# A change to a kernel

A Trainium2 kernel in Tile. Each change is traced through the code before it is run; then its result is given, and at the end why.

## The inputs

From the reference program:

~~~python
D_MODEL = 1024
BATCH = 1
SEQ = 256
DEPTH = 2
N_MIXERS = 2
N_LRU = (DEPTH + 1) // 2
N_FOX = DEPTH // 2
D_RNN = D_MODEL
LRU_BLOCKS = 16
LRU_BLOCK_DIM = D_RNN // LRU_BLOCKS
CONV_WIDTH = 4
LRU_C = 8.0
N_HEADS = 16
HEAD_DIM = D_MODEL // N_HEADS
Q_BLOCK = 128
D_FF = 4 * D_MODEL
EPS = 1e-6
NEG_INF = -1e30
DEPTH_2 = 1
SB_WIDTH = D_MODEL // 2
SB_HEAD_DIM = 64
SB_HEADS = SB_WIDTH // SB_HEAD_DIM
SB_BLOCK = 128
HGRN_WIDTH = D_MODEL // 2
HGRN_HEAD_DIM = 128
HGRN_HEADS = HGRN_WIDTH // HGRN_HEAD_DIM
HGRN_CHUNK = 64
N_EXPERTS = 32
TOP_K = 4
D_FF_2 = D_MODEL
SWIGLU_ALPHA = 1.702
SWIGLU_LIMIT = 7.0
EXPERT_BLOCK = 128
DEEPNORM_ALPHA = (2 * DEPTH_2) ** 0.25
DEEPNORM_BETA = (8 * DEPTH_2) ** -0.25
LN_EPS = 1e-5
RMS_EPS = 1e-6
IN_SPLITS = (SB_WIDTH, SB_WIDTH, SB_WIDTH, HGRN_WIDTH, HGRN_WIDTH, HGRN_WIDTH, HGRN_WIDTH, D_MODEL, D_MODEL)
IN_WIDTH = sum(IN_SPLITS)
_drawn_inputs = setup_inputs
def setup_inputs(seed=0):
    out = dict(first_inputs(seed))
    for name, value in second_inputs(seed + 1).items():
        if name != "x":
            out[name + "_2"] = value
    return out
def setup_inputs(seed=0):
    import zlib
    import numpy as np
    out = dict(_drawn_inputs(seed))
    spreads = {}
    factors = {'mix_norm': 3.349,
     'lru_b_r': 3.881,
     'lru_b_i': 2.952,
     'fox_q_gain': 8.0,
     'fox_k_gain': 7.45,
     'hgrn_lb_logits_2': 28.173,
     'hgrn_norm_g_2': 29.556,
     'router_b_2': 16.643,
     'expert_b_up_2': 26.175,
     'expert_b_down_2': 8.0,
     'ln2_b_2': 2.738}
    for name, (base, spread) in spreads.items():
        noise = np.random.default_rng([zlib.crc32(name.encode()), seed]).standard_normal(out[name].shape)
        drawn = base * np.exp(spread * noise) if base else spread * noise
        out[name] = __import__('jax').numpy.asarray(drawn.astype(out[name].dtype))
    for name, factor in factors.items():
        out[name] = (out[name] * factor).astype(out[name].dtype)
    return out
~~~

## The kernel

This version passes the check below. Parts that the changes do not touch are left out, as marked.

~~~python
from contextlib import ExitStack
import numpy as np
import concourse.bass as bass
import concourse.tile as tile
from concourse import mybir
from concourse._compat import with_exitstack
F32 = mybir.dt.float32
F32R = mybir.dt.float32r
BF = mybir.dt.bfloat16
I32 = mybir.dt.int32
U32 = mybir.dt.uint32
U8 = mybir.dt.uint8
# ... lines 13 to 17 left out
D = 1024
KT = 8
S = 256
DFF = 4096
NE = 32
EPS = 1e-6
LN_EPS = 1e-5
ALPHA = 2.0 ** 0.25
NEG = -1e30
LEVELS = [128, 64, 32, 16, 8, 4, 2, 1]
SLOTS = 64
NA, NF, NG = 5, 4, 2
TAKEN = 118
WIDE = {12: 2}
MIX_ORDER = [2048, 1536, 3072, 0, 512, 1024, 3584, 4096, 4608, 2560, 5120]
def rank_of_position():
    rest = iter(range(2 + len(WIDE), NE))
    return [0, 1] + [WIDE[p] if p in WIDE else next(rest) for p in range(2, NE)]
def phases():
    out, left = [], None
    for p in range(NE):
        if p in WIDE and left is not None:
            out.append(("D", left))
            left = None
        out.append(("U", p))
        if left is not None:
            out.append(("D", left))
        left = p
        if p in WIDE:
            out.append(("D", p))
            left = None
    return out + [("D", left)]
PHASES = phases()
# ... lines 51 to 55 left out
def vector_rows(i):
    rows = {
        "mix_norm": i["mix_norm"], "conv_w": i["lru_conv_w"], "conv_b": i["lru_conv_b"], "b_r": i["lru_b_r"],
        "b_i": i["lru_b_i"], "lam": i["lru_lambda"], "mlp_norm": i["mlp_norm"], "norm_g": i["hgrn_norm_g_2"],
        "ln1_gp": in_pairs(i["ln1_g_2"]), "ln1_bp": in_pairs(i["ln1_b_2"]),
        "lb": i["hgrn_lb_logits_2"], "ln1_g": i["ln1_g_2"], "ln1_b": i["ln1_b_2"],
        "q_gain": np.tile(i["fox_q_gain"], 2), "k_gain": np.tile(i["fox_k_gain"], 2),
    }
    rows = {n: np.asarray(a).reshape(-1, 128) for n, a in rows.items()}
    n = 0
    for name, a in rows.items():
        VROWS[name] = n
        n += a.shape[0]
    return np.concatenate(list(rows.values()))
# ... lines 70 to 73 left out
def shape_constants():
# ... lines 75 to 82 left out
    f["slots"] = np.broadcast_to(1 + np.arange(128), (128, 128))
# ... lines 84 to 95 left out
    f["first"] = block & (i[:, None] % NE == 0)
# ... lines 97 to 112 left out
    return {"cf": np.ascontiguousarray(cf), "cb": bfc, "um": um, "fx": fox.astype(np.float32), "ident": np.eye(128, dtype=np.float32)}
shape_constants()
@with_exitstack
def fused(ctx: ExitStack, tc: tile.TileContext, d, out, dbg=None):
# ... lines 117 to 122 left out
    consts = ctx.enter_context(tc.tile_pool(name="consts", bufs=1))
# ... lines 124 to 127 left out
    class Part:
        def __init__(self, k, n):
            self.ap = area[:, k * 2048:(k + n) * 2048]
        def tile(self, shape, dtype, tag=None, name=None):
            assert shape == [128, self.ap.shape[1]] and dtype == F32
            return self.ap
    parts_A = [Part(0, 2), Part(3, 2), Part(2, 1)]
    singles_A = [Part(k, 1) for k in range(4)]
    def mm(name="mm"):
        return ps.tile([128, 512], F32, tag="mm", name=name)
    def acc(name="acc"):
        return pa.tile([128, 1024], F32, tag="acc", name=name)
    x = xpool.tile([128, 2, D], F32, name="x")
    xf = x.rearrange("p a (k t) -> p (a k) t", t=S)
    ident = consts.tile([128, 128], F32, name="ident")
# ... lines 143 to 145 left out
    ncd = CF["slots"][0]
# ... lines 147 to 151 left out
    def C(name, rows=128):
        o, w = CF[name]
        return cd[:rows, o:o + w] if o < ncd else cf[:rows, o - ncd:o - ncd + w]
# ... lines 155 to 172 left out
    def small_consts(cp):
        pool.dma_start(bf_row, d["fox_b_f"].to_broadcast([128, 16]))
# ... lines 175 to 183 left out
    def log_sigmoid(pl, z, rows, n, tag, aside=False):
        t = [pl.tile([128, n], F32, tag=f"{tag}{i}", name=f"{tag}{i}", bufs=1)[:rows] for i in range(4)]
# ... lines 186 to 218 left out
    def rsqrt(pl, v, shape, tag, bufs=2):
        y = pl.tile(shape, F32, tag=tag + "y", name=tag + "y", bufs=bufs)
        t = pl.tile(shape, F32, tag=tag + "t", name=tag + "t", bufs=bufs)
# ... lines 222 to 227 left out
    def norm_chain(pl, st, mv, tag, bias=True):
        q = pl.tile([128, 5], F32, name=f"{tag}q", bufs=1)
# ... lines 230 to 256 left out
                if next(g, gens) is gens:
                    gens.remove(g)
    def split(dst_h, dst_l, src):
        act.copy(dst_h, src)
# ... lines 261 to 267 stand in the diff
    def load_chunk(pl, key, e, j):
        two = pl in paired
        r = pl.tile([128, 4096 if two else 2048], F32, tag="raw", name="raw")
        if j < KT:
            ap = rows_by(w_up[e, j // 2 * 256:j // 2 * 256 + 256, :], e, 2)
            parts = [(0, ap if two else ap[:, j % 2:j % 2 + 1])]
        else:
# ... lines 275 to 277 left out
            if key == NE - 1 and m == 1:
                ap = parts[0][1]
                n = 4 if two else 2
                parts = [(k * D, ap[:, k:k + 1]) for k in range(n)] if not two else \
                    [(0, ap[:, 0:2])] + [(k * D, ap[:, k:k + 1]) for k in (2, 3)]
# ... lines 283 to 285 left out
        for k in range(2 if two else 1):
            chunk_of[key, j + k] = r[:, k * 2048:(k + 1) * 2048]
        return 2 if two else 1
    def fill(*first_ones):
        for i, pl in first_ones:
            pos, j = ORDER[i]
            load_chunk(pl, pos, pos, j)
# ... lines 293 to 299 stand in the diff
            if j == 0 and pos >= 2:
                e = sp.value_load(ids[0:1, pos:pos + 1], min_val=0, max_val=NE - 1)
                expert_of[pos] = ds(e, 1)
            stream["next"] += load_chunk(pl, pos, pos if pos < 2 else expert_of[pos], j)
# ... lines 304 to 336 left out
    def split_to(h):
        while state["split"] <= min(h, 2 * len(plan) - 1):
# ... lines 339 to 350 left out
            for q in (slice(0, 512), slice(512, 1024)) if i == 0 else (slice(0, 1024),):
                copy, sub = [e[n % len(e)] for e in state["share"]]
                if copy == "d":
                    dve.tensor_copy(wh[:, q], src[:, q])
                else:
                    act.copy(wh[:, q], src[:, q])
                lows.append((i, pool if sub == "p" else dve, wl[:, q], src[:, q], wh[:, q].bitcast(F32)))
# ... lines 358 to 378 left out
    def cols_of(w, c0):
        return [(w[r:r + 512, c0:c0 + 512].rearrange("(k p) c -> p k c", p=128), 4) for r in range(0, D, 512)]
    def rows_of(w, r0, rows):
        return [(w[r:r + 256, :].rearrange("(k p) c -> p k c", p=128), 2) for r in range(r0, r0 + rows, 256)]
# ... lines 383 to 388 left out
    def row_weights(w, r0, rows):
        return Weights(rows_of(w, r0, rows))
    def make_plan():
        w = d["lru_w_in"][0]
        for c0 in (D, D + 512, 0, 512):
            plan.extend(cols_of(w, c0))
        n = len(plan)
        plan.extend(rows_of(d["lru_w_out"][0], 0, D))
        whole.extend(range(n, len(plan)))
        for layer in range(2):
            w1, w2 = d["mlp_w1"][layer], d["mlp_w2"][layer]
            plan.extend(cols_of(w1, 0))
            for g in range(8):
                if g < 7:
                    plan.extend(cols_of(w1, (g + 1) * 512))
                plan.extend(rows_of(w2, g * 512, 512))
            if layer == 0:
                w = d["fox_w_in"][0]
                for g in range(6):
                    if g < 4:
                        for j in range(3):
                            plan.extend(quarter_of(w, j * D + g * 256))
                    if g >= 2:
                        plan.extend(rows_of(d["fox_w_out"][0], 256 * (g - 2), 256))
        for c0 in MIX_ORDER:
            plan.extend(cols_of(d["w_in_2"][0], c0))
        for n in ("w_branch_sb_2", "w_branch_hgrn_2"):
            for g in range(2):
                plan.extend(branch_of(d[n][0], g))
        plan.extend(rows_of(d["w_out_2"][0], 0, D))
    make_plan()
    def three(out_ap, lh, ll, rh, rl, first, last):
        pe.matmul(out_ap, lh, rh, start=first, stop=False, skip_group_check=True)
# ... lines 422 to 452 left out
    def accum(a, w, aH, aL, steps, first):
        for n, (i, k) in enumerate(steps):
            wh, wl = w[i]
            for f in range(KT):
                s = slice(f * 128, (f + 1) * 128)
                three(a[f // 2][:, f % 2], wh[:, s], wl[:, s], aH[:, k, :], aL[:, k, :],
                      first and n == 0 and f % 2 == 0, False)
    def last_banks(a, w, aH, aL, steps, fresh=False):
        split_to(w.half(steps[-1][0]) + 2)
        def bank(b):
            for n, (i, k) in enumerate(steps):
                wh, wl = w.held(i)
                for f in (2 * b, 2 * b + 1):
                    s = slice(f * 128, (f + 1) * 128)
# ... lines 467 to 470 left out
    def operand(bank, scale_col, at=4, rows=True):
        hH = hpool.tile([128, KT, S], F32R, tag="hH", name="hH")
        hL = hpool.tile([128, KT, S], F32R, tag="hL", name="hL")
        if scale_col is not None:
            sums = mp.tile([128, 2, S], F32, name="sums", bufs=1)
        def high(b):
            two = slice(2 * b, 2 * b + 2)
            if scale_col is None:
                act.copy(hH[:, two], xf[:, two])
# ... lines 480 to 482 left out
        def low(b):
            two = slice(2 * b, 2 * b + 2)
# ... lines 485 to 490 left out
        def square(b):
            if scale_col is None:
                return
            sq = sums if b == 0 else mp.tile([128, 2, S], F32, name="sq", bufs=2)
# ... lines 495 to 499 left out
            if b == 3:
                pool.tensor_add(sums[:, 0], sums[:, 0], sums[:, 1])
                dve.tensor_add(sq[:, 0], sq[:, 0], sq[:, 1])
                dve.tensor_add(sums[:, 0], sums[:, 0], sq[:, 0])
            elif b:
                (dve if bank is None and b == 2 else pool).tensor_add(sums, sums, sq)
# ... lines 506 to 528 left out
        def scales():
            p = mm("pss")
            for t in range(2):
                pe.matmul(p[:, t:t + 1], sums[:, 0, t * 128:(t + 1) * 128], ones[:, 0:1],
                          start=(t == 0), stop=True, skip_group_check=True)
            run(norm_scale(p[:, 0:2], rs, rows))
        state["pending"].append((at, scales))
        return hH, hL, rs
    def norm_scale(ss, rs, rows):
# ... lines 538 to 541 left out
        rs.append(y)
        col = [slice(t, t + 1) for t in range(2)]
        dve.tensor_scalar(v, ss, 1.0 / D, EPS, op0=OP.mult, op1=OP.add)
# ... lines 545 to 555 left out
        if rows:
            dg = npool.tile([128, 2, 128], F32, name="dg", tag="junk", bufs=1)
            rs.append(dg)
            for t in range(2):
                dve.tensor_scalar_mul(dg[:, t], ident, y[:, t:t + 1])
# ... lines 561 to 576 left out
    mp = mlp_pool.enter_context(tc.tile_pool(name="mlp", bufs=2, reuse_waits="tile"))
    with tc.tile_pool(name="lru", bufs=1) as lp:
# ... lines 579 to 616 left out
        def gates(g):
# ... lines 618 to 647 left out
        def root(g):
# ... lines 649 to 741 left out
    def mlp(layer, h, scale_col, at=4, rows=True, middle={}):
        hH, hL, rs = h
        NG = DFF // 512
# ... lines 745 to 1022 left out
    with ExitStack() as mixo, ExitStack() as attn:
        mo_ = mixo.enter_context(tc.tile_pool(name="mixo", bufs=1, reuse_waits="tile"))
        mp = attn.enter_context(tc.tile_pool(name="mix", bufs=1, reuse_waits="tile"))
# ... lines 1026 to 1029 left out
        gates = [mo_.tile([128, KT, S], F32, name=f"gate{i}") for i in range(2)]
        hix = ExitStack()
        hip = hix.enter_context(tc.tile_pool(name="hgrnv", bufs=1, reuse_waits="tile"))
# ... lines 1033 to 1035 left out
        cmp_ = cmx.enter_context(tc.tile_pool(name="sums", bufs=1, reuse_waits="tile"))
# ... lines 1037 to 1040 left out
        hi = hip.tile([128, 2, 512], F32, name="hi")
# ... lines 1042 to 1089 left out
        def halves(ap, m):
            return ap.rearrange("p h (b m) -> p (h b) m", m=m).rearrange("p (n two) m -> p n two m", two=2)
        def prepare(li):
# ... lines 1093 to 1102 left out
            cv, zv, qv, kv = (halves(q, m) for q in (cum, zz, hq, hk))
# ... lines 1104 to 1106 left out
            else:
                dve.tensor_sub(cv[:, :, 0], cv[:, :, 0, m - 1:m].to_broadcast([128, 4 * nb, m]), cv[:, :, 0])
# ... lines 1109 to 1112 left out
        def level(li):
            zz = zzs.pop(li)
            if li == 0:
# ... lines 1116 to 1119 left out
                act.copy(scT[:, :, 2, :], p)
            else:
                for t in range(2):
# ... lines 1123 to 1126 left out
                    dve.copy_predicated(scT[:, :, t], um[:, li - 1][:, None, :].to_broadcast([128, 4, 128]), p)
        def diagonal():
            for t in range(2):
# ... lines 1130 to 1133 left out
                dve.copy_predicated(scT[:, :, t], um[:, 7][:, None, :].to_broadcast([128, 4, 128]), p)
        hs = {}
        def hgrn_out():
            ms = mp.tile([128, 8], F32, name="oms")
            po = [mm("pHO").rearrange("p (h e) -> p h e", h=4) for _ in range(2)]
            for t in range(2):
                for hd in range(4):
                    vs = hi[:, :, hd * 128:(hd + 1) * 128]
# ... lines 1142 to 1153 left out
        def hgrn_norm():
# ... lines 1155 to 1158 left out
            for t in range(2):
                on = scT[:, :, t]
                dve.tensor_mul(on, po[t], rr[:, 4 * t:4 * t + 4, None].to_broadcast([128, 4, 128]))
                hs["on"].append(on)
        def hgrn_turn():
            for t in range(2):
                p = mm("pHT").rearrange("p (h t) -> p h t", h=4)
                for hd in range(4):
                    pe.transpose(p[:, hd], hs["on"][t][:, hd], ident)
                s = slice(t * 128, (t + 1) * 128)
# ... lines 1169 to 1171 left out
        def sb_logits(pr):
# ... lines 1173 to 1184 left out
            for q, s in ((pz[0], slice(0, 4)), (pz[1][:, 0:2], slice(4, 6))):
                dve.scalar_tensor_tensor(u[:, s], q, 0.0, u[:, s], op0=OP.max, op1=OP.add)
            pool.tensor_mul(u[:, 0:4], u[:, 0:4], C("before")[:, None, :].to_broadcast([128, 4, 128]))
            act.copy(sh, u)
# ... lines 1189 to 1218 left out
        act.copy(kT, p)
        p = tmj(1024, [lambda: level(1), None, lambda: prepare(3)])
        act.copy(sv, p)
        sb_logits(0)
        for s in range(4):
            hooks = [None, lambda s=s: level(2 + s), lambda s=s: (sb_sums(s), prepare(4 + s))]
            if s < 3:
                i, g = divmod(s, 2)
                p = fm(3584 + s * 512, hooks)
                (act.copy if g else dve.tensor_copy)(gates[i][:, 4 * g:4 * g + 4], p)
            else:
                p = tmj(2560, hooks)
                act.copy(hi, p)
            sb_values(s)
            if s < 3:
                sb_logits(s + 1)
        sbx.close()
# ... lines 1236 to 1242 stand in the diff
        second = ctx.enter_context(tc.tile_pool(name="second", bufs=NG // 2, side="right", reuse_waits="tile"))
# ... lines 1244 to 1250 stand in the diff
        hgrn_out()
        hix.close()
        mH = hpool.tile([128, KT, S], F32R, tag="hH", name="mH")
        mL = hpool.tile([128, KT, S], F32R, tag="hL", name="mL")
        def branch(i, g, wn, hooks=None):
            s = slice(4 * g, 4 * g + 4)
# ... lines 1257 to 1259 left out
            dve.tensor_mul(gates[i][:, s], gates[i][:, s], p)
            if i == 1:
                dve.tensor_add(gates[1][:, s], gates[0][:, s], gates[1][:, s])
                split(mH[:, s], mL[:, s], gates[1][:, s])
        state["share"] = ("a", "dp")
        branch(0, 0, "w_branch_sb_2", [hgrn_norm])
        hgrn_turn()
        branch(0, 1, "w_branch_sb_2")
# ... lines 1268 to 1274 stand in the diff
        sp.dma_start(rwr, d["router_w_2"][0].rearrange("(k p) e -> p k e", p=128))
        rbr = npool.tile([128, NE], F32, name="rbr", tag="rs")
        sp.dma_start(rbr, d["router_b_2"].to_broadcast([128, NE]))
        branch(1, 0, "w_branch_hgrn_2")
        state["share"] = ("a", "d")
        branch(1, 1, "w_branch_hgrn_2")
        mixo.close()
# ... lines 1282 to 1288 stand in the diff
        for g in range(4):
            sp.dma_start(bias[32 * g:32 * g + 32], d["expert_b_up_2"][0][:, g % 2 * D:g % 2 * D + D])
        route_b = mo.tile([128, 2, 128], BF, name="route_b")
        upto_b, ones_b = route_b[:, 0], route_b[:, 1]
# ... lines 1293 to 1295 left out
        dve.tensor_scalar_mul(ident_a, ident, ALPHA)
# ... lines 1297 to 1299 left out
        def router_weights():
            for n, name in enumerate(("ln1_g", "ln1_b")):
                col = V[:, VROWS[name]:VROWS[name] + KT, None].to_broadcast([128, KT, NE])
# ... lines 1303 to 1306 left out
        def router_centre(rsum):
# ... lines 1308 to 1310 left out
            dve.scalar_tensor_tensor(rwc, p[:, 0:1].to_broadcast([128, KT, NE]), -1.0 / D, rw2[:, 0],
# ... lines 1312 to 1317 left out
        def steps_of(w, steps, t, c, first=False, last=False):
            s = slice(c * 512, (c + 1) * 512)
            for n, (i, k) in enumerate(steps):
                wh, wl = w.held(i)
                three(a[t, c], mH[:, k, t * 128:(t + 1) * 128], mL[:, k, t * 128:(t + 1) * 128],
                      wh[:, s], wl[:, s], first and n == 0, last and n == len(steps) - 1)
        def out_proj(w, steps, first=False):
            for i, k in steps:
                w[i]
                for t in range(2):
                    for c in range(2):
                        steps_of(w, [(i, k)], t, c, first and k == 0)
        out_proj(w, [(i, i) for i in range(4)], True)
        w = row_weights(d["w_out_2"][0], 512, 512)
        out_proj(w, [(0, 4), (1, 5)])
        wp2x.close()
        rawE = ctx.enter_context(tc.tile_pool(name="rawE", bufs=1, side="right", reuse_waits="tile"))
        paired.append(rawE)
# ... lines 1336 to 1342 stand in the diff
            for k in range(KT):
                pe.matmul(a[t, k // 4][:, k % 4 * 128:k % 4 * 128 + 128], xf[:, k, t * 128:(t + 1) * 128], ident_a,
                          start=False, stop=False, skip_group_check=True)
# ... lines 1346 to 1352 left out
        xs = [n3f[:, t * D:t * D + D].rearrange("p (k t) -> p k t", k=KT) for t in range(2)]
        st = mo.tile([128, 2, 2, 6], F32, name="st")
        mv = mo.tile([128, 2, 2], F32, name="mv")
        M4 = mo.tile([128, 2, 4, NE], BF, name="M4")
        M = M4[:, :, 0]
        lg = mo.tile([128, 2, NE], F32, name="lg")
        m8 = mo.tile([128, 2, 8], F32, name="m8")
        RG = mo.tile([128, 2, 2, NE], F32, name="RG")
        rn, nm, norms = {}, {}, {}
        def residual(t, c):
            steps_of(w, [(2, 6), (3, 7)], t, c, last=True)
            def add():
                if t and c:
                    dve.bn_stats(st[:, t, c], a[t, c])
                act.copy(x[:, t, c * 512:(c + 1) * 512], a[t, c])
# ... lines 1368 to 1370 left out
        def cross(t, c):
            p = acc("pT")[:, :512]
            for k in range(4):
                pe.transpose(p[:, k * 128:(k + 1) * 128], x[:, t, (4 * c + k) * 128:(4 * c + k + 1) * 128], ident)
            act.copy(xs[t][:, 4 * c:4 * c + 4], p.rearrange("p (k t) -> p k t", k=4))
# ... lines 1376 to 1385 left out
        def chosen():
# ... lines 1387 to 1389 left out
            dve.tensor_tensor(oh, C("experts")[:, None, None, :].to_broadcast([128, 2, 4, NE]),
                              top[:, :, 8:12, None].to_broadcast([128, 2, 4, NE]), op=OP.is_equal)
            with nc.allow_low_precision("zeros and ones"):
                dve.tensor_reduce(M, oh.rearrange("p t j e -> p t e j"), AX.X, OP.add)
        def spread(P, rc, s0):
            dve.tensor_tensor(P, C("slots")[:, None, s0:s0 + SLOTS].to_broadcast([128, 2, SLOTS]),
                              rc.to_broadcast([128, 2, SLOTS]), op=OP.is_equal)
# ... lines 1397 to 1410 left out
        paired.append(rawC)
        fill((14, rawC))
        first_sel = hpool.tile([128, 2, SLOTS], F32R, tag="hH", name="first_sel")
        pls[0], pls[1] = mm("pl"), mm("pl")
# ... lines 1415 to 1424 left out
        act.copy(first_sel, C("first")[:, :, None].to_broadcast([128, 2, SLOTS]))
        for t in range(2):
            for c in range(2):
                h = slice(c * 512, (c + 1) * 512)
# ... lines 1429 to 1434 left out
        early_hps = [[bank("hp") for _ in range(2)]]
        first_bias(early_hps, first_sel.rearrange("p b s -> p (b s)"))
        warm = mm("warm")
# ... lines 1438 to 1444 stand in the diff
        pe.matmul(pr[:, 1], upto_b, M[:, 1], start=False, stop=True, skip_group_check=True)
        keep_warm(2)
# ... lines 1447 to 1458 stand in the diff
    Q = ml.tile([128, 2, NE], F32R, name="Q")
    cnt = ml.tile([128, 1], F32, name="cnt")
    ids = ml.tile([1, NE], I32, name="ids")
    lst = ml.tile([1, 2, 16], I32, name="ovlst")
    novi = ml.tile([1, 1], I32, name="novi")
    wk = ctx.enter_context(tc.tile_pool(name="moewk", bufs=2, reuse_waits="tile"))
    gcol, bcol = [V[:, VROWS[n]:VROWS[n] + KT, None].to_broadcast([128, KT, SLOTS]) for n in ("ln1_gp", "ln1_bp")]
    def first_gather(P, xT, of):
        xp = x.rearrange("t a (m p j) -> t a m j p", m=4, j=2)
        for s in of:
            p = mm("pX").rearrange("p (k s) -> p k s", k=KT)
            for k in range(s.start, s.stop):
                for t in range(2):
                    pe.matmul(p[:, k], xp[:, t, k // 2, k % 2], P[:, t], start=(k == s.start and t == 0),
                              stop=(k == s.stop - 1 and t == 1), skip_group_check=True)
            if s.stop == 2:
                for k in range(2):
                    act.activation(xT[:, k], p[:, k], AF.Identity, scale=vc("ln1_gp", k), bias=vc("ln1_bp", k))
                continue
# ... lines 1478 to 1491 stand in the diff
        for i, t in ((0, 0), (1, 0), (0, 1), (1, 1), (2, 0), (2, 1)):
            for k in range(KT):
                pe.matmul(p[:, k], n3p[:, i, t, k // 2, k % 2], P[:, t],
                          start=(i + k + t == 0), stop=(i == 2 and t == 1), skip_group_check=True)
        for s in (slice(0, 4), slice(4, 8)):
            dve.tensor_mul(xT[:, s], p[:, s], gcol[:, s])
            dve.tensor_add(xT[:, s], xT[:, s], bcol[:, s])
    def gate_slots(P, gc):
        G = wk.tile([128, 2, 2, SLOTS], F32, name="G", bufs=1)
        for t in range(2):
            dve.tensor_scalar_mul(G[:, t], P[:, t, None, :].to_broadcast([128, 2, SLOTS]), gc[:, t])
        return G
    def turned_gates(G, PT, psum=mm):
        p = psum("pG")
        for t in range(2):
            pe.transpose(p[:, t * 128:(t + 1) * 128], G[:, t].rearrange("p a s -> p (a s)"), ident)
        gcol = wk.tile([128, 1], F32, name="gcol", bufs=4)
        dve.tensor_reduce(gcol, p[:, :S], AX.X, OP.add)
        dve.tensor_scalar(PT, p[:, :S], 0.0, None, op0=OP.is_gt)
        return gcol
    def first_layer(hps, xTs, sel, chunks, release):
        if sel is not None:
            first_bias(hps, sel)
        for k in range(KT):
            w = chunks(k)
            for hp, xT in zip(hps, xTs):
                for b in range(2):
                    for g in range(2):
                        c0 = g * D + b * 512
                        pe.matmul(hp[b][64 * g:64 * g + 64], xT[:, k],
                                  w[:, c0:c0 + 512], start=False, stop=(k == KT - 1), skip_group_check=True)
            release(k)
    def gated(hp, second=False):
        hv = [p.rearrange("p (j two) -> p j two", two=2) for p in hp]
        xall = wk.tile([128, 2, 256], F32, name="xl", bufs=1)
        xl = [xall[:, b] for b in range(2)]
        both = wk.tile([128, 2, 256], F32, name="sgm2", tag="xT") if second else \
            wk.tile([128, 2, 256], F32, name="sgm", bufs=1)
        sgm = [both[:, b] for b in range(2)]
        def gate(b):
            dve.tensor_scalar_min(sgm[b], hv[b][:, :, 0], 7.0)
            act.activation(sgm[b], sgm[b], AF.Sigmoid, scale=1.702)
        def clip(b):
            dve.tensor_scalar(xl[b], hv[b][:, :, 1], 7.0, -7.0, op0=OP.min, op1=OP.max)
        def gated_x(b):
            dve.scalar_tensor_tensor(sgm[b], hv[b][:, :, 0], 7.0, sgm[b], op0=OP.min, op1=OP.mult)
        def product(b):
            dve.scalar_tensor_tensor(xl[b], xl[b], 1.0, sgm[b], op0=OP.add, op1=OP.mult)
# ... lines 1540 to 1548 left out
    def turned(xl, psum=mm, tag="sgm"):
        p = psum("paT").rearrange("p (i t) -> p i t", i=4)
        rows = xl.rearrange("t b j -> t (b j)").rearrange("t (p i) -> t i p", i=4)
        aT = wk.tile([128, 4, 128], F32, name="aT", tag="xT") if tag == "xT" else \
            wk.tile([128, 4, 128], F32, name="aT", tag="sgm", bufs=1)
        for i in range(4):
            pe.transpose(p[:, i], rows[:, i], ident)
        for i in (0, 2):
            act.copy(aT[:, i:i + 2], p[:, i:i + 2])
        return aT
    def second_layer(aT, chunks, release, banks=None, behind=None):
# ... lines 1560 to 1562 left out
        py = [b() if callable(b) else b for b in banks]
        for q in range(4):
            w = chunks(KT + q)
            for i in range(2):
# ... lines 1567 to 1570 left out
                for c in range(2):
                    pe.matmul(py[c], aT[:, j, g * 64:(g + 1) * 64],
                              w[:, i * D + c * 512:i * D + c * 512 + 512], start=(kt == 0), stop=(kt == KT - 1),
# ... lines 1574 to 1577 left out
    def keep(py, gcol, y=None):
        y = wk.tile([128, D], F32R, name="y", bufs=1) if y is None else y
        for c in range(2):
            s, h = slice(c * 512, (c + 1) * 512), slice(64 * c, 64 * c + 64)
# ... lines 1582 to 1585 left out
    def combine(y, PT):
        for t in range(2):
            for c in range(2):
                s = slice(c * 512, (c + 1) * 512)
                p = mm("pC")
# ... lines 1591 to 1597 stand in the diff
        for t in range(2):
            pe.matmul(pc[:, 1, 0:1], M4[:, t].rearrange("p a e -> p (a e)"), ones_b[:, 0:1],
                      start=False, stop=(t == 1), skip_group_check=True)
        krow = wk.tile([128, NE], F32, name="krow", bufs=1)
        dve.scalar_tensor_tensor(krow, pc[:, 0], 32.0, C("tie"), op0=OP.mult, op1=OP.add)
        dve.tensor_copy(cnt, pc[:, 1, 0:1])
        kcol = wk.tile([128, 1], F32, name="kcol", bufs=1)
        dve.scalar_tensor_tensor(kcol, cnt, 32.0, C("tiecol"), op0=OP.mult, op1=OP.add)
        rk = wk.tile([128, 1], F32, name="rk", bufs=1)
        tmp32 = wk.tile([128, NE], F32, name="tmp32", bufs=1)
        dve.tensor_scalar(tmp32, krow, kcol, 0.0, op0=OP.is_gt, op1=OP.add, accum_out=rk)
        rk2 = wk.tile([128, 2], F32, name="rk2", bufs=1)
        dve.scalar_tensor_tensor(rk2, rk.to_broadcast([128, 2]), 1.0, C("block"), op0=OP.add, op1=OP.mult)
        dve.tensor_tensor(Q, C("ranks")[:, None, :].to_broadcast([128, 2, NE]),
                          rk2[:, :, None].to_broadcast([128, 2, NE]), op=OP.is_equal)
    def number_experts():
        pid = mm("pid")
        pe.matmul(pid[:1, :NE], C("idcol", 32), Q[:32, 0].bitcast(F32), start=True, stop=True)
        dve.tensor_copy(ids, pid[:1, :NE])
    def by_token():
        prg = mm("prg")
        for n in range(2):
            for t in range(2):
                pe.transpose(prg[:32, n * 256 + t * 128:n * 256 + (t + 1) * 128], RG[:, n, t], ident)
        act.copy(RGT[:32], prg[:32].rearrange("p (n t) -> p n t", n=2))
    def by_position():
        prp = mm("prp").rearrange("p (n t e) -> p n t e", n=8, t=2)
        for n in range(2):
            for t in range(2):
                pe.matmul(prp[:, n, t], RGT[:32, n, t * 128:(t + 1) * 128], Q[:32, 0].bitcast(F32), start=(n + t == 0), stop=True,
                          skip_group_check=True)
        dve.tensor_copy(RP, prp[:, 0:2])
    def gates_of_tokens():
        gs = wk.tile([128, 2], F32, name="gs", bufs=1)
        gn = wk.tile([128, 2], F32, name="gn", bufs=1)
# ... lines 1633 to 1636 left out
        dve.tensor_mul(lg, lg, M)
        dve.tensor_reduce(gs, lg, AX.X, OP.add)
        dve.reciprocal(gs, gs)
        for t in range(2):
            dve.tensor_scalar_mul(RG[:, 1, t], lg[:, t], gs[:, t:t + 1])
    def residual_sum():
        for c in range(2):
            s = slice(c * 512, (c + 1) * 512)
            gain = mm("pg")
            for k in range(4):
                pe.matmul(gain[:, k * 128:(k + 1) * 128], vc("ln1_g", 4 * c + k).to_broadcast([128, 128]), ident,
# ... lines 1648 to 1658 stand in the diff
        cum = wk.tile([1, 2 * NE], F32, name="ovcum", bufs=1)
        both = wk.tile([1, 2, 16, 2 * NE], BF, name="ovboth", tag="y", bufs=1)
        eq, es = both[:, 0], both[:, 1]
        pcp = mm("pcp")
        for h in range(2):
            s = slice(h * NE, (h + 1) * NE)
            pe.matmul(pcp[:1, s], cnt[:32], Q[:32, 0].bitcast(F32), start=(h == 0), stop=True, skip_group_check=True)
        dve.tensor_tensor(ov, pcp[:1, :2 * NE], C("caps", 1), op=OP.is_gt)
        dve.tensor_tensor_scan(cum, ones[:1, 0:1].to_broadcast([1, 2 * NE]), ov, 0.0, op0=OP.mult, op1=OP.add)
        dve.tensor_copy(novi, cum[:, 2 * NE - 1:])
        dve.tensor_tensor(eq, cum[:, None, :].to_broadcast([1, 16, 2 * NE]),
                          C("sixteen", 1)[:, :, None].to_broadcast([1, 16, 2 * NE]), op=OP.is_equal)
        dve.tensor_mul(eq, eq, ov[:, None, :].to_broadcast([1, 16, 2 * NE]))
        lstf = wk.tile([1, 16], F32, name="lstf", bufs=1)
        for n, name in enumerate(("pairs", "places")):
            dve.tensor_mul(es, eq, C(name, 1)[:, None, :].to_broadcast([1, 16, 2 * NE]))
# ... lines 1675 to 1678 left out
    for pos in range(NE):
        us_of[pos] = [(no + j, j) for j in range(2 if pos in WIDE else 1)]
        no += len(us_of[pos])
    ready = {}
    def columns(pos):
        src = RG if pos < 2 else RP
        return src[:, 0, :, pos:pos + 1], src[:, 1, :, pos:pos + 1]
    def spread_units(pos):
        for no, j in us_of[pos]:
            ready[no] = {"P": wk.tile([128, 2, SLOTS], BF, name="P")}
            spread(ready[no]["P"], columns(pos)[0], j * SLOTS)
    def spread_gates(no, pos):
        ready[no]["G"] = gate_slots(ready[no]["P"], columns(pos)[1])
    def gather_units(pos):
        for no, _ in us_of[pos]:
            ready[no]["xT"] = wk.tile([128, KT, SLOTS], F32, name="xT")
            gather(ready[no]["P"], ready[no]["xT"])
# ... lines 1696 to 1722 stand in the diff
        sel = wk.tile([128, 2, SLOTS], F32R, name="sel", tag="xl", bufs=1)
        dve.tensor_copy(sel, q.bitcast(F32).to_broadcast([128, 2, SLOTS]))
        return sel.rearrange("p g s -> p (g s)")
    hps_of, aT_of, xl_of = {}, {}, {}
    def select_next(n):
        if n + 1 < len(PHASES) and PHASES[n + 1][0] == "U":
            p = PHASES[n + 1][1]
            sels.append(select(Q[:, :, p:p + 1]))
    def handed_back(pos, j):
        load_to(NUMBER[pos, j] + 1 + len(slots))
        for f in later.get((pos, j), ()):
            f()
    def first_of(n, pos):
        units = us_of[pos]
        go_on = PHASES[n + 1] if PHASES[n + 1] == ("D", pos - 1) else None
        def release(j):
            handed_back(pos, j)
            if j == 0 and go_on:
# ... lines 1741 to 1747 stand in the diff
                if pos + 1 < NE:
                    spread_units(pos + 1)
        hps_of[pos] = [[bank("hp") for _ in range(2)] for _ in units] if pos else early_hps
        first_layer(hps_of[pos], [ready[no]["xT"] for no, _ in units], sels.pop() if pos else None,
                    lambda j: chunk_of.pop((pos, j)), release)
        if pos in WIDE:
            xl_of[pos] = gated(hps_of[pos][0])
        for k, (no, _) in enumerate(units):
            if k:
                spread_gates(no, pos)
# ... lines 1758 to 1764 stand in the diff
        def kept(j):
            if j not in held:
                held[j] = chunk_of.pop((pos, j))
            return held[j]
        def release(j):
            handed_back(pos, j)
        if pos not in aT_of:
# ... lines 1772 to 1774 left out
        if len(units) == 1:
            select_next(n)
        for k, (no, _) in enumerate(units):
# ... lines 1778 to 1782 left out
            if more:
                aT_of[pos] = turned(xl_of.pop(pos))
                select_next(n)
            if waiting:
                combine(*waiting.pop())
            waiting.append((keep(py, ready[no]["g"]), ready[no]["PT"]))
            del ready[no]
    ln2 = []
    def gains():
        ln2.append(second.tile([128, 4, D], F32, tag="raw", name="ln2"))
        for n in range(2):
            sp.dma_start(ln2[0][:, n], d["ln2"][n:n + 1].to_broadcast([128, D]))
    later[NE - 3, 10] = [gains]
    fin, rs = {}, {}
    def sums(parts):
        for t, c in parts:
            fin[t, c] = mm("fin")
            pe.matmul(fin[t, c], ident, x[:, t, c * 512:(c + 1) * 512], start=True, stop=False)
    halves_of = [slice(0, 512), slice(512, 1024)]
    def last_norm(y, PT, root):
        u = area[:, :2 * D].rearrange("p (t c) -> p t c", t=2)
        q = wk.tile([128, 16], F32, name="lnq", bufs=1)
        st = wk.tile([128, 2, 2, 6], F32, name="lnst", bufs=1)
        gain, bias = ln2[0][:, 0], ln2[0][:, 1]
        mv = q[:, 0:4].rearrange("p (t n) -> p t n", n=2)
# ... lines 1808 to 1814 stand in the diff
        dve.tensor_scalar_add(v, mv[:, :, 1], LN_EPS)
        def scaled(t, c):
            s = halves_of[c]
            dve.scalar_tensor_tensor(u[:, t, s], fin[t, c], mean[:, t:t + 1], gain[:, s], op0=OP.add, op1=OP.mult)
        def finish(t, c):
            s = halves_of[c]
            dve.scalar_tensor_tensor(u[:, t, s], u[:, t, s], ys[:, t:t + 1], bias[:, s], op0=OP.mult, op1=OP.add)
            sp.dma_start(out[0, t * 128:(t + 1) * 128, s], u[:, t, s])
        if root:
            act.activation(ys, v, AF.Sqrt)
        else:
            dve.tensor_scalar(ys.bitcast(I32), v.bitcast(I32), -0.5, 1597463007.0, op0=OP.mult, op1=OP.add)
        dve.tensor_scalar_mul(mean, mv[:, :, 0], -1.0)
        dve.tensor_scalar_mul(w, v, -0.5)
        scaled(0, 0)
        if root:
            dve.reciprocal(ys, ys)
        for _ in range(1 if root else 3):
            dve.tensor_mul(h, ys, ys)
            dve.tensor_mul(h, h, w)
            dve.scalar_tensor_tensor(ys, h, 1.5, ys, op0=OP.add, op1=OP.mult)
        finish(0, 0)
# ... lines 1837 to 1842 stand in the diff
            pe.matmul(fin[t, c], PT[:, t * 128:(t + 1) * 128], y[:, halves_of[c]], start=False, stop=False)
    def last_gate():
# ... lines 1845 to 1853 stand in the diff
    def one_bank():
        p = bank("py")
        return [p[0:64], p[64:128]]
    def two_banks():
        return [lambda c=c: bank("py")[64 * c:64 * c + 64] for c in range(2)]
    for n, (kind, pos) in enumerate(PHASES):
# ... lines 1860 to 1864 left out
    y, PT = waiting.pop()
    last_norm(y, PT, True)
# ... lines 1867 to 1869 left out
    with tc.For_i(0, n_over, 1) as i:
# ... lines 1871 to 1873 left out
        rc = wk.tile([128, 2, 2, 1], F32, name="rc", bufs=1)
# ... lines 1875 to 1878 left out
        for j in range(2):
            xT = wk.tile([128, KT, SLOTS], F32, name="xT")
            PTo = first.tile([128, S], F32R, tag="raw", name="PTo")
            yo = first.tile([128, D], F32R, tag="raw", name="yo")
            P = wk.tile([128, 2, SLOTS], BF, name="P")
            spread(P, rc[:, 0], j * SLOTS)
            gather(P, xT)
            g = turned_gates(gate_slots(P, rc[:, 1]), PTo)
            hp = [bank("hp") for _ in range(2)]
            def chunks(k):
                load_chunk(singles_A[k % 4], "over", ds(e, 1), k)
                return chunk_of["over", k]
            first_layer([hp], [xT], select(Q[:, :, ds(place, 1)]), chunks, lambda k: None)
# ... lines 1892 to 1898 stand in the diff
def kernel(**inputs):
    import concourse.bacc as _bacc
    import concourse.tile as _tile
# ... lines 1902 to 1905 left out
    values.update(laid_out(inputs))
    values.update(shape_constants())
# ... lines 1908 to 1910 left out
    out = nc.dram_tensor("out_0_dram", (1, S, D), F32, kind="ExternalOutput").ap()
# ... lines 1912 to 1915 left out
~~~

## The check

Each version is built for the chip and then run in the instruction-level simulator with its race detector on. The run must end, and the outputs must be finite and agree with the reference within bounds. A version can fail by a data race, a semaphore race, a deadlock, NaN or inf, wrong values, a read of memory that it has not written, or a refusal by the build. The simulator fills memory that was never written with NaN and refuses most reads of bytes that still belong to an earlier tile. Tile gives a tile its slot at its first write; tiles of one tag take their slots in the order in which the code first writes them, while other ready work may be reordered; a deadlock over slots is found when the kernel is built. The race detector takes semaphore waits and drains, with what follows from them, as order. Queue order serves between TensorE's matmuls and transposes, except in the row-tile case below; on another engine it does not order a compute instruction's write after an earlier compute instruction's read, whatever the distance. It also counts as data races, when nothing orders them, two engines on one PSUM bank and 32-partition quadrant, reads included; two matmuls from different row tiles of one tiling mode into one bank and quadrant; and two Pool instructions in which different Q7 cores both read or both write the same 16 partitions, the cores being counted from each operand's start partition. A wait on an engine's compute instruction covers its earlier compute instructions. Most reads of SBUF or PSUM bytes last written under another tensor's name are refused, padding included.

## Change 1, to the kernel above

~~~diff
--- before.py
+++ after.py
@@ -261,7 +261,7 @@
         dve.tensor_sub(dst_l, src, dst_h.bitcast(F32))
     w_up, w_dn = d["expert_w_up_2"][0], d["expert_w_down_2"][0]
     stream = {"next": 0}
-    chunk_of, expert_of, paired = {}, {}, []
+    chunk_of, expert_of, paired, one_by_one = {}, {}, [], {}
     def rows_by(ap, e, n):
         return ap.rearrange("(p n) c -> p n c", n=n) if isinstance(e, int) else \
             ap.rearrange("o (p n) c -> (o p) n c", n=n)
@@ -293,7 +293,7 @@
     def load_to(n):
         while stream["next"] < min(n, 12 * NE):
             i = stream["next"]
-            pl = slots[i % len(slots)]
+            pl = one_by_one.get(i, slots[i % len(slots)])
             if pl in paired and n < i + 2:
                 break
             pos, j = ORDER[i]
@@ -1236,7 +1236,7 @@
         cmx.close()
         first = ctx.enter_context(tc.tile_pool(name="first", bufs=NF // 2, side="right", reuse_waits="tile"))
         paired.append(first)
-        fill((0, first), (2, first))
+        fill((4, first), (6, first))
         state["ahead"] = 3
         p = fm(5120, [lambda: level(6), lambda: level(7), diagonal])
         lvx.close()
@@ -1244,7 +1244,7 @@
         paired.append(second)
         paired.extend(parts_A[:2])
         assert state["loaded"] == TAKEN, (state["loaded"], len(plan))
-        fill((4, second), (6, parts_A[0]))
+        fill((0, parts_A[0]), (8, second))
         act.activation(gates[0], gates[0], AF.Sigmoid)
         act.activation(gates[1][:, :4], gates[1][:, :4], AF.Sigmoid)
         act.activation(gates[1][:, 4:], p, AF.Sigmoid)
@@ -1268,7 +1268,7 @@
         attn.close()
         third = ctx.enter_context(tc.tile_pool(name="third", bufs=1, side="right", reuse_waits="tile"))
         paired.append(third)
-        fill((10, third))
+        fill((12, third))
         mb = ctx.enter_context(tc.tile_pool(name="bias", bufs=1, side="right", reuse_waits="tile"))
         bup = mb.tile([128, D], F32R, name="bup")
         rwr = npool.tile([128, KT, NE], F32, name="rwr", tag="rB", bufs=1)
@@ -1282,7 +1282,7 @@
         mo = ctx.enter_context(tc.tile_pool(name="moe", bufs=1, side="right", reuse_waits="tile"))
         rawD = ctx.enter_context(tc.tile_pool(name="rawD", bufs=1, side="right", reuse_waits="tile"))
         paired.append(rawD)
-        fill((8, rawD))
+        fill((10, rawD))
         n3 = mo.tile([128, 3, 2, D], BF, name="n3")
         n3f = n3.rearrange("p i t c -> p (i t c)").bitcast(F32)
         bias = n3f[:, 2 * D:]
@@ -1336,7 +1336,7 @@
         fill((18, rawE))
         rsum = router_weights()
         split_to(w.half(3))
-        fill((12, parts_A[1]), (16, parts_A[2]))
+        fill((2, parts_A[1]), (16, parts_A[2]))
         act.copy(bup, bias)
         dve.tensor_sub(bup[64:128], bias[64:128], bup[64:128].bitcast(F32))
         for t in range(2):
@@ -1438,7 +1438,7 @@
         def keep_warm(n):
             for _ in range(n):
                 pe.matmul(warm[:, :128], ones, ones, start=True, stop=True, skip_group_check=True)
-        keep_warm(4)
+        keep_warm(7)
         pr = mm("prk").rearrange("p (a e) -> p a e", e=NE)
         pe.matmul(pr[:, 0], upto_b, M[:, 0], start=True, stop=True, skip_group_check=True)
         pe.matmul(pr[:, 1], ones_b, M[:, 0], start=False, stop=False, skip_group_check=True)
@@ -1447,12 +1447,14 @@
         P0 = mo.tile([128, 2, SLOTS], F32, name="P0")
         dve.tensor_mul(RG[:, 0], pr[:, 0:2], M)
         spread(P0, RG[:, 0, :, 0:1], 0)
+        dve.tensor_copy(M4[:, :, 1:4], M[:, :, None, :].to_broadcast([128, 2, 3, NE]))
         dump("lg", lg)
     dense.close()
     rawF = ctx.enter_context(tc.tile_pool(name="rawF", bufs=1, side="right", reuse_waits="tile"))
     fill((17, rawF))
-    slots = [first] * 4 + [second] * 2 + [parts_A[0]] * 2 + [rawD] * 2 + [third] * 2 + [parts_A[1]] * 2 + \
+    slots = [parts_A[0]] * 2 + [parts_A[1]] * 2 + [first] * 4 + [second] * 2 + [rawD] * 2 + [third] * 2 + \
         [rawC] * 2 + [parts_A[2], rawF] + [rawE] * 2
+    one_by_one.update({len(slots) + n: Part(n if n < 2 else n + 1, 1) for n in range(4)})
     stream["next"] = len(slots)
     ml = ctx.enter_context(tc.tile_pool(name="moel", bufs=1, reuse_waits="tile"))
     RP = ml.tile([128, 2, 2, NE], F32, name="RP")
@@ -1478,14 +1480,15 @@
             dve.tensor_mul(xT[:, s], p[:, s], gcol[:, s])
             dve.tensor_add(xT[:, s], xT[:, s], bcol[:, s])
     def three_parts(t):
-        for c in range(2):
-            s = slice(c * 512, (c + 1) * 512)
-            r = wk.tile([128, 512], F32, name="r", tag=("xl", "sgm")[c], bufs=1)
-            hi, mid, lo = [n3[:, i, t, s] for i in range(3)]
-            act.copy(hi, x[:, t, s])
-            dve.tensor_sub(r, x[:, t, s], hi)
-            act.copy(mid, r)
-            dve.tensor_sub(lo, r, mid)
+        halves = [slice(0, 512), slice(512, 1024)]
+        rest = [wk.tile([128, 512], F32, name="r", tag=g, bufs=1) for g in ("xl", "sgm")]
+        for s in halves:
+            act.copy(n3[:, 0, t, s], x[:, t, s])
+        for r, s in zip(rest, halves):
+            dve.tensor_sub(r, x[:, t, s], n3[:, 0, t, s])
+            act.copy(n3[:, 1, t, s], r)
+        for r, s in zip(rest, halves):
+            dve.tensor_sub(n3[:, 2, t, s], r, n3[:, 1, t, s])
     def gather(P, xT):
         n3p = n3.rearrange("t i a (m p j) -> t i a m j p", m=4, j=2)
         p = mm("pX").rearrange("p (k s) -> p k s", k=KT)
@@ -1591,7 +1594,6 @@
                 pe.matmul(p, PT[:, t * 128:(t + 1) * 128], y[:, s], start=True, stop=True)
                 dve.tensor_add(x[:, t, s], x[:, t, s], p)
     def rank_experts():
-        dve.tensor_copy(M4[:, :, 1:4], M[:, :, None, :].to_broadcast([128, 2, 3, NE]))
         pc = mm("pcnt").rearrange("p (a e) -> p a e", e=NE)
         pe.matmul(pc[:, 0], ones_b, M[:, 0], start=True, stop=False, skip_group_check=True)
         pe.matmul(pc[:, 0], ones_b, M[:, 1], start=False, stop=True, skip_group_check=True)
@@ -1648,11 +1650,23 @@
                           start=(k == 0), stop=True, skip_group_check=True)
             for t in range(2):
                 dve.scalar_tensor_tensor(x[:, t, s], x[:, t, s], ALPHA, gain, op0=OP.mult, op1=OP.mult)
+    def biases():
+        rows = wk.tile([128, D], F32, name="rows", tag="y", bufs=1)
+        pool.dma_start(rows[:NE], d["expert_b_down_2"][0])
+        pool.dma_start(rows[32:33], d["ln1_b_2"])
+        gates = wk.tile([128, 2, S], F32, name="gates", tag="xT")
+        pool.memset(gates[32:33, 1], ALPHA)
+        prg = mm("prg")
+        for t in range(2):
+            pe.transpose(prg[:32, t * 128:(t + 1) * 128], RG[:, 1, t], ident)
+        act.copy(gates[:32, 1], prg[:32, :S])
+        summed.extend([rows, gates])
     def start_sum(c):
+        rows, gates = summed
         s = slice(c * 512, (c + 1) * 512)
         for t in range(2):
             p = mm("pbd")
-            pe.matmul(p, RGT[:33, 1, t * 128:(t + 1) * 128], rows[:33, s], start=True, stop=True)
+            pe.matmul(p, gates[:33, 1, t * 128:(t + 1) * 128], rows[:33, s], start=True, stop=True)
             dve.tensor_add(x[:, t, s], x[:, t, s], p)
     def list_overflow():
         ov = wk.tile([1, 2 * NE], F32, name="ov", bufs=1)
@@ -1696,27 +1710,22 @@
     def turn_gates(no, psum):
         ready[no]["PT"] = wk.tile([128, S], F32R, name="PT")
         ready[no]["g"] = turned_gates(ready[no]["G"], ready[no]["PT"], psum)
-    waiting = []
-    sels = []
+    waiting, sels, summed = [], [], []
     ready[0] = {"P": P0}
     ready[0]["xT"] = wk.tile([128, KT, SLOTS], F32, name="xT")
-    first_gather(P0, ready[0]["xT"], (slice(0, 2), slice(2, 5)))
-    rows = wk.tile([128, D], F32, name="rows", tag="y", bufs=1)
-    pool.dma_start(rows[:NE], d["expert_b_down_2"][0])
-    pool.dma_start(rows[32:33], d["ln1_b_2"])
+    first_gather(P0, ready[0]["xT"], (slice(0, 2),))
+    rank_experts()
+    first_gather(P0, ready[0]["xT"], (slice(2, 5),))
     RGT = wk.tile([128, 2, S], F32, name="RGT", tag="xT")
-    pool.memset(RGT[32:33], ALPHA)
-    rank_experts()
     later = {
-        (0, 0): [number_experts],
-        (0, 1): [lambda: first_gather(P0, ready[0]["xT"], (slice(5, 8),))],
-        (0, 2): [lambda: three_parts(0)],
-        (0, 3): [lambda: three_parts(1)],
-        (0, 4): [gates_of_tokens],
+        (0, 0): [number_experts, lambda: three_parts(0), lambda: three_parts(1)],
+        (0, 1): [lambda: first_gather(P0, ready[0]["xT"], (slice(5, 8),)), gates_of_tokens],
+        (0, 5): [lambda: sels.append(select(Q[:, :, 1:2]))],
         (1, 1): [by_token],
         (1, 3): [by_position],
-        (1, 4): [residual_sum],
-        (1, 7): [lambda: start_sum(0), lambda: start_sum(1)],
+        (2, 1): [residual_sum],
+        (4, 4): [biases],
+        (4, 7): [lambda: start_sum(0), lambda: start_sum(1)],
         (3, 5): [list_overflow],
     }
     def select(q):
@@ -1741,7 +1750,7 @@
                 xl_of[pos - 1] = gated(hps_of.pop(pos - 1)[0])
             if j == (1 if pos == NE - 1 else 3) and waiting:
                 combine(*waiting.pop())
-            if j == 5 and go_on:
+            if j == (4 if pos == NE - 1 else 5) and go_on:
                 aT_of[pos - 1] = turned(xl_of.pop(pos - 1))
             if j == 6:
                 spread_gates(units[0][0], pos)
@@ -1758,7 +1767,8 @@
             turn_gates(no, bank if pos == NE - 1 else mm)
         if pos + 1 < NE:
             gather_units(pos + 1)
-        select_next(n)
+        if pos:
+            select_next(n)
     def second_of(n, pos, middle=None):
         units = us_of[pos]
         held = {}
@@ -1808,7 +1818,8 @@
         mean, v, w, ys, h = [q[:, 4 + 2 * i:6 + 2 * i] for i in range(5)]
         for c in range(2):
             for t in range(2):
-                pe.matmul(fin[t, c], PT[:, t * 128:(t + 1) * 128], y[:, halves_of[c]], start=False, stop=True)
+                if root:
+                    pe.matmul(fin[t, c], PT[:, t * 128:(t + 1) * 128], y[:, halves_of[c]], start=False, stop=True)
                 dve.bn_stats(st[:, t, c], fin[t, c])
         for t in range(2):
             dve.bn_aggr(mv[:, t], st[:, t].rearrange("p a b -> p (a b)"))
@@ -1837,6 +1848,8 @@
         for t, c in ((0, 1), (1, 0), (1, 1)):
             scaled(t, c)
             finish(t, c)
+        for t, c in ((0, 0), (0, 1), (1, 0), (1, 1)) if root else ():
+            act.copy(x[:, t, halves_of[c]], fin[t, c])
     def join():
         y, PT = waiting.pop()
         for t, c in ((1, 0), (1, 1), (0, 0), (0, 1)):
@@ -1845,9 +1858,9 @@
         xl_of[NE - 1] = gated(hps_of[NE - 1][0], True)
     def last_turn():
         aT_of[NE - 1] = turned(xl_of.pop(NE - 1), bank, "xT")
-    later[NE - 1, 6] = [lambda: sums([(1, 0), (1, 1)])]
-    later[NE - 2, KT] = [last_gate, lambda: sums([(0, 0)])]
-    later[NE - 2, KT + 1] = [lambda: sums([(0, 1)])]
+    later[NE - 1, 5] = [lambda: sums([(1, 0), (1, 1)])]
+    later[NE - 1, 6] = [lambda: sums([(0, 0), (0, 1)])]
+    later[NE - 2, KT] = [last_gate]
     later[NE - 2, KT + 2] = [last_turn]
     later[NE - 1, KT] = [lambda: act.preload_act_table_set("sqrt_and_others")]
     later[NE - 1, KT + 1] = [join]
@@ -1892,7 +1905,7 @@
             py = second_layer(turned(gated(hp)), chunks, None)
             combine(keep(py, g, yo), PTo)
         sums([(t, c) for t in range(2) for c in range(2)])
-        last_norm(y, PT, False)
+        last_norm(None, None, False)
 _INS = ['mlp_w1', 'mlp_w2', 'lru_w_in', 'lru_w_r', 'lru_w_i', 'lru_w_out', 'fox_w_in', 'fox_b_f', 'fox_w_out',
         'w_in_2', 'w_branch_sb_2', 'w_branch_hgrn_2', 'w_out_2', 'ln1_b_2', 'router_w_2', 'router_b_2',
         'expert_w_up_2', 'expert_b_up_2', 'expert_w_down_2', 'expert_b_down_2']
~~~

### Trace

1. Hunks in diff order.
 - `one_by_one` dict added; `load_to` picks `pl = one_by_one.get(i, slots[i % len(slots)])`.
 - Fills renumbered: 4 and 6 to `first`, 0 to `parts_A[0]`, 8 to `second`, 12 to `third`, 10 to `rawD`, 2 to `parts_A[1]`.
 - `keep_warm(7)`: bank `warm`.
 - The `M4[:, :, 1:4]` copy moves up beside P0.
 - `slots` reordered; `one_by_one` filled for four indices over `area`.
 - `three_parts`: two `r` tiles, tags xl and sgm, interleaved; writes n3.
 - `biases` added: `rows` (tag y), `gates` (tag xT), one mm bank; `start_sum` reads them.
 - `rank_experts` moves between the gathers; `RGT` loses its memset; `later` is rearranged.
 - `turned` at j 4 for the last position; `select_next` skipped for pos 0.
 - `last_norm`: matmul only if `root`, and `fin` is copied back to x. Sums keys move. The final call takes None.

2. Fills against slots. The new list has 2+2+4+2+2+2+2+2+2 = 20 entries: A0 0-1, A1 2-3, first 4-7, second 8-9, rawD 10-11, third 12-13, rawC 14-15, A2 16, rawF 17, rawE 18-19. Fills are 4, 6, 0, 8, 12, 10, 18, 2, 16, 14, 17. Each paired fill covers two indices, so 0 to 19 are covered once, each by the pool its slot names. `first` has two buffers and takes 4 then 6, later 24 then 26, in use order. This closes.

3. `one_by_one`. With `len(slots)` 20: 20 → Part(0,1), 21 → Part(1,1), 22 → Part(3,1), 23 → Part(4,1). A0 is Part(0,2) and A1 is Part(3,2), so the regions are exactly those of chunks 0, 1, 2, 3. The shape [128, 2048] meets the assert in `Part.tile`. The unpaired branch takes `ap[:, j % 2:j % 2 + 1]`, the same rows the paired form puts in half j%2. Bytes and layout close.

4. When are those four loaded? `handed_back` runs `load_to(NUMBER[pos, j] + 1 + len(slots))` and only then `for f in later.get((pos, j), ())`. `stream["next"]` starts at 20. First trip: U0, k = 0, `release(0)`, `handed_back(0, 0)`, chunk number 0, so n = 21. `while 20 < 21` is entered with i = 20.
 Before the change the pool for 20 was `slots[0]` = `first`, in `paired`, and `n < i + 2` is 21 < 22, so the loop broke. The load waited for `handed_back(0, 1)`, n = 22.
 Now `pl` is a fresh `Part(0, 1)`. Only `parts_A[:2]` and pools were put in `paired`, and `Part` defines no equality, so `pl in paired` is false. No break.

5. Which chunk is 20? The `ORDER` line is left out. `phases()` gives U0, U1, D0, U2: 8 + 8 + 4 = 20 chunks, then U2. The fills of 0 to 19 pass `pos` as the static expert, which is right only for positions 0 and 1, and this agrees. If the stream follows the phases, chunk 20 is (2, 0).
 Then `if j == 0 and pos >= 2:` holds and `sp.value_load(ids[0:1, pos:pos + 1], ...)` is emitted with pos 2.

6. Who writes `ids` before that? It is `ids = ml.tile([1, NE], I32, name="ids")`, a fresh tile. The one printed writer is `dve.tensor_copy(ids, pid[:1, :NE])` in `number_experts`. The only printed call is `(0, 0): [number_experts, ...]` in `later`. `rank_experts` writes Q and cnt, not ids. Within `handed_back(0, 0)`, `load_to(21)` comes first and `number_experts` after. So in program order the value load of `ids[0, 2]` precedes every write of `ids`. Dependencies are taken from program order, so the later copy cannot serve the earlier read; at best it becomes a write after that read. The read finds bytes never written under this name.
 Could `release(0)` be skipped for U0? `first_layer` calls `release(k)` for each k, and `release` begins with `handed_back(pos, j)` before testing `go_on`. It is not skipped. The fault stands.

7. `three_parts`. Tags xl and sgm hold one buffer each. For t = 0 both `r` are written, copied, then read by the last subtractions; t = 1 writes them again after those reads in code order. `sel` for position 1 (tag xl) is written at (0, 5), and U1's `first_bias` reads it before `gated` at a later release writes `xall`. U0 has no `go_on`, so no `gated` comes between. `if pos:` prevents a second append. This closes.

8. `RGT`. Its first write is now `act.copy(RGT[:32], ...)` at (1, 1); `by_position` reads rows :32 only. Tag xT has two buffers: xT of position 1 holds one, xT of position 0 ended with U0. RGT is last read at (1, 3), before `gather_units(2)`. This closes. `gates_of_tokens` at (0, 1) precedes `by_token` and the gate spread at j 6.

9. `biases` at (4, 4). The y of D2 is consumed by `combine` at j 3 of U4, so `rows` gets tag y's slot. `start_sum` at (4, 7) reads it before D3's `keep` writes y. `gates` takes the xT slot left by position 3 and ends before `gather_units(5)`. Rows :32 of `gates` come from ScalarE and its row 32 from the memset; `rows` is filled by the two DMAs; the matmul reads :33. All are written.

10. `residual_sum` at (2, 1) scales x by ALPHA and gain. D0's output reaches x first through the `combine` at (2, 3), so no expert output is scaled. `three_parts` and the last `first_gather` read x earlier, in U0. This closes.

11. `last_norm`. In the root call each `fin` is completed and copied to x, so x then includes the last expert. The final call starts sums from x with the identity; y and PT are not touched because `if root` guards both. The final sums matmul has `stop=False`, so the group is left open when `bn_stats` reads; the Trainium skill says `last_mm` has no hardware effect (PSUM), so the value is complete. Whether the simulator objects is not shown, and step 6 is met much earlier in any case.

12. Weighing. The certain fault is in the first release of the expert stream: chunk 20 became loadable singly, so its expert index is read from `ids` one release sooner, ahead of `number_experts`. It does not depend on a schedule. The remaining doubt is the unseen `ORDER` and whether an unwritten tile is caught by the tool as a read of unwritten memory or as a build refusal. The forecast is a read of memory never written.

Verdict before the run: it reads memory that it has not written, or goes out of bounds (chance of passing: 6 in 100).

### Result

The version read memory that it had not written, or went out of bounds.

~~~text
RuntimeError: Attempt to read data for sbuf tensor ids_8853 (id: 840) accessed memory that's potentially conflicting with
  - cd_73 (line 147, id: 9)
~~~

## Trying a fix

Step 6 found this fault: sp.value_load reads ids for chunk 20 before number_experts writes it. The message's ids_8853 (id 840) is that tile; its bytes still belong to cd_73 (id 9, line 147). The repair must write ids before the first release, keeping the single loads.

~~~diff
--- before.py
+++ after.py
@@ -1717,7 +1717,8 @@
     rank_experts()
     first_gather(P0, ready[0]["xT"], (slice(2, 5),))
+    number_experts()
     RGT = wk.tile([128, 2, S], F32, name="RGT", tag="xT")
     later = {
-        (0, 0): [number_experts, lambda: three_parts(0), lambda: three_parts(1)],
+        (0, 0): [lambda: three_parts(0), lambda: three_parts(1)],
         (0, 1): [lambda: first_gather(P0, ready[0]["xT"], (slice(5, 8),)), gates_of_tokens],
         (0, 5): [lambda: sels.append(select(Q[:, :, 1:2]))],
~~~

Q is complete after rank_experts, so number_experts can fill ids before load_to(21) reads it. The order of the mm tiles stays pcnt, pX, pid, and no tile is added. Remaining risks were hidden by the early stop: ln2 now waits for the slot of chunks (31, 0) and (31, 1), and the loop's sums leave stop=False before bn_stats. Neither shows a dependency cycle or a wrong value in the printed lines. Chance of passing: 77 in 100.

The patched version passed the check.

The run confirms that writing `ids` ahead of the releases is enough; the patched version was not run on a chip. The patch cures the fault and keeps the single loads, giving up `number_experts` as work behind chunk 0. "Must write ids before the first release" is too strong: within `handed_back(0, 0)`, a write ahead of `load_to` would also do. The forecast's (31, 0) and (31, 1) rest on left-out `ORDER`.

## Why change 1 failed

The rule that decides is the check's: most reads of bytes that still belong to an earlier tile are refused, this value load's among them. Tile takes dependencies in code order, from its access history, so a copy written later cannot serve the load.

Before the change, the break for a paired pool kept chunk 20 back until `handed_back(0, 1)`, after `number_experts`. A chip (not run) would be harmed by the code's own order: leftover bits would choose position 2's expert weights.

The trace in hindsight. Step 4 decided it; steps 5 and 6 carried it to the unwritten `ids`, and all three hold. Steps 4 and 5 rested on the left-out `NUMBER` and `ORDER` lines; the refused read of `ids` fits both. The result settles step 12's doubt about how the tool would object: it was a runtime refusal over `cd`'s old bytes. Step 11's open group with `stop=False` is unchanged in the patched version; the pass does not settle it, since the loop over `n_over` may not have run its body on these inputs.

To carry over. When a change can let a prefetch load be issued sooner, as when its slot stops being paired, recompute the first release at which each chunk may load, and check that the index its address is read from is written earlier in code order, including callbacks run after the load in the same release.
